# A change to a kernel

A Trainium2 kernel in Tile. Each change is traced through the code before it is run; then its result is given, and at the end why.

## The reference

~~~python
import math
import jax, jax.numpy as jnp
from jax import lax
import numpy as np
D_MODEL = 1024
BATCH = 1
SEQ = 1024
DEPTH = 2
N_A_LAYERS = DEPTH // 2
N_B_LAYERS = DEPTH - N_A_LAYERS
CONV_WIDTH = D_MODEL
CONV_KERNEL = 31
N_HEADS = D_MODEL // 128
HEAD_DIM = 64
V_DIM = 2 * HEAD_DIM
ATTN_WIDTH = N_HEADS * V_DIM
Q_BLOCK = 128
EPS = 1e-6
kernel_name = "yoco_conformer_diffattn_hybrid"
def _rms_norm(x, g):
    xf = x.astype(jnp.float32)
    y = xf * lax.rsqrt(jnp.mean(xf * xf, axis=-1, keepdims=True) + EPS)
    return (y * g.astype(jnp.float32)).astype(x.dtype)
def _layer_norm(x, g, b):
    xf = x.astype(jnp.float32)
    mu = jnp.mean(xf, axis=-1, keepdims=True)
    var = jnp.mean(jnp.square(xf - mu), axis=-1, keepdims=True)
    y = (xf - mu) * lax.rsqrt(var + EPS)
    return (y * g.astype(jnp.float32) + b.astype(jnp.float32)).astype(x.dtype)
def _alibi_slopes():
    i = jnp.arange(1, N_HEADS + 1, dtype=jnp.float32)
    return jnp.exp2(-8.0 * i / N_HEADS)
def _causal_depthwise_conv(u, w, b):
    k = w[:, None, :].astype(u.dtype)
    y = lax.conv_general_dilated(u, k, window_strides=(1,), padding=[(CONV_KERNEL - 1, 0)],
                                 dimension_numbers=("NWC", "WIO", "NWC"),
                                 feature_group_count=u.shape[-1])
    return y + b.astype(u.dtype)
def _conformer_conv_layer(x, g_pre, w_in, w_dw, b_dw, ln_g, ln_b, w_out, g_post):
    h = _rms_norm(x, g_pre)
    u = h @ w_in
    a, b, z = jnp.split(u, 3, axis=-1)
    c = a * jax.nn.sigmoid(b)
    c = _causal_depthwise_conv(c, w_dw, b_dw)
    c = jax.nn.silu(_layer_norm(c, ln_g, ln_b))
    y = (c * jax.nn.silu(z)) @ w_out
    return x + _rms_norm(y, g_post)
def _diff_attention(q, k, v, lam):
    bsz, seq = q.shape[0], q.shape[1]
    nblk = seq // Q_BLOCK
    qb = q.reshape(bsz, nblk, Q_BLOCK, N_HEADS, 2, HEAD_DIM).transpose(1, 0, 2, 3, 4, 5)
    slopes = _alibi_slopes()
    kpos = jnp.arange(seq)
    scale = HEAD_DIM ** -0.5
    def one_block(args):
        qi, blk = args
        qpos = blk * Q_BLOCK + jnp.arange(Q_BLOCK)
        dist = (qpos[:, None] - kpos[None, :]).astype(jnp.float32)
        bias = jnp.where(dist[None] >= 0, -slopes[:, None, None] * dist[None], -jnp.inf)
        s = jnp.einsum("bqhcd,bkhcd->bhcqk", qi, k, preferred_element_type=jnp.float32)
        p = jax.nn.softmax(s * scale + bias[None, :, None], axis=-1)
        attn = p[:, :, 0] - lam * p[:, :, 1]
        return jnp.einsum("bhqk,bkhe->bqhe", attn.astype(v.dtype), v)
    out = lax.map(one_block, (qb, jnp.arange(nblk)))
    return out.transpose(1, 0, 2, 3, 4).reshape(bsz, seq, N_HEADS, V_DIM)
def _diff_attn_layer(x, k, v, layer_idx, g_pre, w_in, lam_p, g_sub, w_out, g_post):
    bsz, seq = x.shape[0], x.shape[1]
    h = _rms_norm(x, g_pre)
    u = h @ w_in
    q = u[..., :2 * N_HEADS * HEAD_DIM].reshape(bsz, seq, N_HEADS, 2, HEAD_DIM)
    z = u[..., 2 * N_HEADS * HEAD_DIM:]
    lam_init = 0.8 - 0.6 * math.exp(-0.3 * layer_idx)
    lp = lam_p.astype(jnp.float32)
    lam = jnp.exp(jnp.sum(lp[0] * lp[1])) - jnp.exp(jnp.sum(lp[2] * lp[3])) + lam_init
    o = _diff_attention(q, k, v, lam)
    o = _rms_norm(o, g_sub) * (1.0 - lam_init)
    o = o.reshape(bsz, seq, ATTN_WIDTH).astype(x.dtype)
    y = (o * jax.nn.silu(z)) @ w_out
    return x + _rms_norm(y, g_post)
def setup_inputs(seed: int = 0) -> dict:
    key = jax.random.key(seed)
    ks = jax.random.split(key, 20)
    D, E, K = D_MODEL, CONV_WIDTH, CONV_KERNEL
    nA, nB = N_A_LAYERS, N_B_LAYERS
    nrm = lambda k, shape, fan: jax.random.normal(k, shape, jnp.float32) * fan ** -0.5
    gain = lambda k, shape: 1.0 + 0.02 * jax.random.normal(k, shape, jnp.float32)
    kv_cols = 2 * N_HEADS * HEAD_DIM + ATTN_WIDTH
    q_cols = 2 * N_HEADS * HEAD_DIM + ATTN_WIDTH
    return {
        "x": jax.random.normal(ks[0], (BATCH, SEQ, D), jnp.float32),
        "a_g_pre": gain(ks[1], (nA, D)),
        "a_w_in": nrm(ks[2], (nA, D, 3 * E), D),
        "a_w_dw": nrm(ks[3], (nA, K, E), K),
        "a_b_dw": 0.02 * jax.random.normal(ks[4], (nA, E), jnp.float32),
        "a_ln_g": gain(ks[5], (nA, E)),
        "a_ln_b": 0.02 * jax.random.normal(ks[6], (nA, E), jnp.float32),
        "a_w_out": nrm(ks[7], (nA, E, D), E),
        "a_g_post": gain(ks[8], (nA, D)),
        "kv_g": gain(ks[9], (D,)),
        "w_kv": nrm(ks[10], (D, kv_cols), D),
        "b_g_pre": gain(ks[11], (nB, D)),
        "b_w_in": nrm(ks[12], (nB, D, q_cols), D),
        "b_lambda": 0.1 * jax.random.normal(ks[13], (nB, 4, HEAD_DIM), jnp.float32),
        "b_g_sub": gain(ks[14], (nB, V_DIM)),
        "b_w_out": nrm(ks[15], (nB, ATTN_WIDTH, D), ATTN_WIDTH),
        "b_g_post": gain(ks[16], (nB, D)),
    }
def reference(x, a_g_pre, a_w_in, a_w_dw, a_b_dw, a_ln_g, a_ln_b, a_w_out, a_g_post,
              kv_g, w_kv, b_g_pre, b_w_in, b_lambda, b_g_sub, b_w_out, b_g_post):
    bsz, seq = x.shape[0], x.shape[1]
    k = v = None
    for l in range(DEPTH):
        if l < N_A_LAYERS:
            x = _conformer_conv_layer(x, a_g_pre[l], a_w_in[l], a_w_dw[l], a_b_dw[l],
                                      a_ln_g[l], a_ln_b[l], a_w_out[l], a_g_post[l])
        else:
            if l == N_A_LAYERS:
                kvh = _rms_norm(x, kv_g) @ w_kv
                k = kvh[..., :2 * N_HEADS * HEAD_DIM].reshape(bsz, seq, N_HEADS, 2, HEAD_DIM)
                v = kvh[..., 2 * N_HEADS * HEAD_DIM:].reshape(bsz, seq, N_HEADS, V_DIM)
            j = l - N_A_LAYERS
            x = _diff_attn_layer(x, k, v, l + 1, b_g_pre[j], b_w_in[j], b_lambda[j],
                                 b_g_sub[j], b_w_out[j], b_g_post[j])
    return x
_drawn_inputs = setup_inputs
def setup_inputs(seed=0):
    import zlib
    import numpy as np
    out = dict(_drawn_inputs(seed))
    spreads = {}
    factors = {'a_g_post': 2.894,
     'kv_g': 3.344,
     'b_g_pre': 3.347,
     'b_lambda': 5.146,
     'b_g_sub': 4.995,
     'b_g_post': 4.947}
    for name, (base, spread) in spreads.items():
        noise = np.random.default_rng([zlib.crc32(name.encode()), seed]).standard_normal(out[name].shape)
        drawn = base * np.exp(spread * noise) if base else spread * noise
        out[name] = __import__('jax').numpy.asarray(drawn.astype(out[name].dtype))
    for name, factor in factors.items():
        out[name] = (out[name] * factor).astype(out[name].dtype)
    return out
~~~

## The kernel

This version passes the check below. Parts that the changes do not touch are left out, as marked.

~~~python
import math
from contextlib import ExitStack
import concourse.bass as bass
import concourse.tile as tile
from concourse import mybir
from concourse.masks import make_identity
from concourse._compat import with_exitstack
F32 = mybir.dt.float32
F32R = mybir.dt.float32r
I32 = mybir.dt.int32
AF = mybir.ActivationFunctionType
ALU = mybir.AluOpType
AX = mybir.AxisListType
PSUM = bass.MemoryType.PSUM
DRAM = bass.MemoryType.DRAM
P = 128
S = 1024
D = 1024
# ... lines 19 to 35 stand in the diff
    def __init__(self, shape, tag=None, phys=None):
        self.shape, self.tag, self.phys = list(shape), tag, phys
        self.lane = None
        self.hist, self.ops, self.left, self.ends = [], set(), 0, {}
    def __getitem__(self, idx):
        idx = idx if isinstance(idx, tuple) else (idx,)
        box = []
        for i, n in enumerate(self.shape):
            s = idx[i] if i < len(idx) else slice(None)
            if isinstance(s, int):
                box.append((s, s + 1))
            else:
                box.append((s.start or 0, n if s.stop is None else s.stop))
        return View(self, box, [lambda ap: ap[idx]],
                    not all(isinstance(s, slice) for s in idx))
    def all(self):
        return self[tuple(slice(None) for _ in self.shape)]
    def ap(self):
        if self.phys is not None:
            return self.phys
        n = math.prod(self.shape[1:])
        ap = self.tag.phys[self.slot][:, :n]
        if len(self.shape) > 2:
            names = "abcde"[: len(self.shape) - 1]
            ap = ap.rearrange(f"p ({' '.join(names)}) -> p {' '.join(names)}",
                              **dict(zip(names, self.shape[1:])))
        return ap
class View:
    def __init__(self, buf, box, steps, _=False):
        self.buf, self.box, self.steps = buf, box, steps
    def _then(self, fn):
        return View(self.buf, self.box, self.steps + [fn])
    def rearrange(self, pat, **kw):
        return self._then(lambda ap: ap.rearrange(pat, **kw))
    def bitcast(self, dt):
        return self._then(lambda ap: ap.bitcast(dt))
# ... lines 72 to 85 left out
    def __init__(self, name, width, bufs, epoch, dtype=F32, space=None):
        self.name, self.width, self.bufs, self.epoch = name, width, bufs, epoch
        self.dtype, self.space = dtype, space
        self.count, self.next = {}, {}
        self.slots = [({}, i) for i in range(bufs)]
        self.phys = None
# ... lines 92 to 102 left out
TUNE = dict(LOOK=0.14, BG=31502, FS=45301, FS0=1201, CS=86770, EV=157158, WT=0.609, CV0=46679,
# ... lines 104 to 176 left out
class Plan:
    def __init__(self, nc):
        self.nc, self.ops, self.tags, self.shift = nc, [], {}, 0
        self.lane, self.gate, self.floor, self.early, self.label = "A", None, 0, False, ""
    def tag(self, name, width, bufs, epoch=None, dtype=F32, space=None):
        self.tags[name] = Tag(name, width, bufs, epoch, dtype, space)
    def tile(self, tag, *shape, lane=None):
        t = self.tags[tag]
        b = Buf([P, *shape], tag=t)
        b.lane = lane or self.lane
        assert math.prod(shape) <= t.width, (tag, shape)
        return b
    def op(self, alts, fn, reads, writes, nbytes=0, gate=None):
        o = Op()
        o.seq = len(self.ops)
        o.shift, o.floor, o.label = self.shift, self.floor, self.label
        o.alts, o.fn, o.args, o.bytes = alts, fn, (reads, writes), nbytes
        o.early = self.early
        o.deps, o.users, o.allocs, o.bufs, o.table, o.soft, o.cols = set(), [], [], set(), None, set(), 128
        if gate is not None:
            o.deps.add(gate)
        for w, views in ((False, reads), (True, writes)):
            for v in views:
# ... lines 200 to 212 left out
                keep = []
# ... lines 214 to 225 left out
    def schedule(self):
# ... lines 227 to 229 left out
        dma = 0.0
# ... lines 231 to 283 left out
        done, order = 0, []
        while done < len(self.ops):
            best = None
            for e in engines:
# ... lines 288 to 309 left out
                if pick is not None:
# ... lines 311 to 314 left out
                    if rush:
                        s, _, pick = min(rush, key=lambda x: x[:2])
# ... lines 317 to 338 left out
            if e == "SP":
                dma = max(s + cost + 650.0, dma) + o.bytes / 360.0
# ... lines 341 to 370 left out
    def emit(self, tc, outer):
# ... lines 372 to 377 left out
        def open_pools(epoch, stack):
            for space in (None, PSUM):
                ts = [t for t in self.tags.values() if t.epoch == epoch and t.space == space]
# ... lines 381 to 385 left out
                for t in ts:
                    t.phys = [pool.tile([P, t.width], t.dtype, name=f"{t.name}_{i}")
# ... lines 388 to 409 left out
    def mm(self, out, pairs, start, stop, cost, gate=None, cols=None):
        k = len(pairs)
        def fn(e, r, w):
            for i in range(k):
                e.matmul(w[0], lhsT=r[2 * i], rhs=r[2 * i + 1], start=start and i == 0,
                         stop=stop and i == k - 1)
        flat = [x for p in pairs for x in p]
        cols = cols or sum(math.prod(b - a for a, b in (y.box if isinstance(y, View) else ((0, P), (0, 1)))[1:])
                   for _, y in pairs)
        out = View(out.buf, out.buf.all().box, out.steps)
        o = self.op([("PE", cost)], fn, flat, [out], 0, gate)
        o.cols = cols * (1 if cost < 400 * k or cols < 200 else 4)
        return o
    def act(self, out, src, func, scale=1.0, bias=0.0, accum=None, psum=False):
        aps = [x for x in (scale, bias) if not isinstance(x, float)]
        cost = 0.833 * out.n + (51 if psum else 93) + 93 * len(aps) + (93 if accum else 0)
        def fn(e, r, w):
            kw = {}
            rest = r[1:]
            kw["scale"] = scale if isinstance(scale, float) else rest.pop(0)
            if not (isinstance(bias, float) and bias == 0.0):
                kw["bias"] = bias if isinstance(bias, float) else rest.pop(0)
            if accum is not None:
                kw["accum_out"] = w[1]
            e.activation(w[0], r[0], func, **kw)
        o = self.op([("ACT", cost)], fn, [src, *aps], [out] + ([accum] if accum else []))
        o.table = {AF.Exp: "exp", AF.Silu: "silu"}.get(func)
        return o
    def copy(self, out, src, psum=False, engines=("ACT",)):
        n = out.n
        cost = {"ACT": 0.833 * n + (51 if psum else 93),
                "DVE": n / (0.96 if psum else 1.92) + 69}
        def fn(e, r, w):
            (e.copy if hasattr(e, "activation") else e.tensor_copy)(w[0], r[0])
        return self.op([(e, cost[e]) for e in engines], fn, [src], [out])
    def tt(self, out, a, b, alu, engines=("DVE",), pool=2.1):
        n = out.n
        cost = {"DVE": n / 0.96 + 69, "POOL": pool * n + 150}
        return self.op([(e, cost[e]) for e in engines],
                lambda e, r, w: e.tensor_tensor(w[0], r[0], r[1], alu), [a, b], [out])
    def ts(self, out, a, s1, s2, o1, o2, fast=False):
        cost = out.n / (1.92 if fast else 0.96) + 69
        sc = [s for s in (s1, s2) if s is not None and not isinstance(s, (int, float))]
        def fn(e, r, w):
            rest = r[1:]
            v = [x if x is None or isinstance(x, (int, float)) else rest.pop(0)
                 for x in (s1, s2)]
            if o2 is None:
                e.tensor_scalar(w[0], r[0], v[0], None, o1)
            else:
                e.tensor_scalar(w[0], r[0], v[0], v[1], o1, o2)
        return self.op([("DVE", cost + 60 * len(sc))], fn, [a, *sc], [out])
    def stt(self, out, a, s, b, o1, o2):
        imm = isinstance(s, float)
        def fn(e, r, w):
            e.scalar_tensor_tensor(w[0], r[0], s if imm else r[2], r[1], o1, o2)
        return self.op([("DVE", out.n / 0.96 + (69 if imm else 129))], fn,
                [a, b] + ([] if imm else [s]), [out])
    def dma(self, out, src, nbytes, gate=None):
# ... lines 469 to 475 stand in the diff
    R = Plan(nc)
    x1_d = Buf([2, P, NT, TH], phys=dr.tile([2, P, NT, TH], F32, name="x1_d"))
# ... lines 478 to 485 stand in the diff
    ones_r = cst.tile([P, P], F32R, name="ones_r")
    nc.vector.tensor_copy(ones_r, ident)
    make_identity(nc, ident)
    warm = cst.tile([P, 1], F32, name="warm")
    nc.vector.memset(warm, 0.0)
    nc.scalar.activation(warm, warm, AF.Exp)
    col_d = cst.tile([P, 1], F32, name="col_d")
    nc.gpsimd.memset(col_d, 1.0 / D)
    col_e = cst.tile([P, 1], F32, name="col_e")
    nc.gpsimd.memset(col_e, 1.0 / P)
    pr = cst.tile([P, C_END], F32, name="pr")
    pr = Buf([P, C_END], phys=pr)
    rn = [Buf([P, TH], phys=cst.tile([P, TH], F32, name=f"rn{t}")) for t in range(2)]
    rt = [Buf([P, 4], phys=cst.tile([P, 4], F32, name=f"rt{t}")) for t in range(2)]
    act = [Buf([P, NT, 2, TH], phys=cst.tile([P, NT, 2, TH], F32R, name=f"act{t}"))
           for t in range(2)]
    R.tag("wraw", 1024, 2)
    R.tag("whl", 2048, 3, dtype=F32R)
    R.tag("tmp", TH, 5)
    R.tag("sm", 4, 24)
    R.tag("sm8", NT, 2)
# ... lines 507 to 526 stand in the diff
        R.tag("vt" + x, 1024, 2 * w - (w == 2), ep, dtype=F32R)
        R.tag("e" + x, w * TH, 5, ep)
        R.tag("at" + x, 1280, w, ep, dtype=F32R)
        R.tag("fx" + x, 1024, 1, ep, dtype=F32R)
        R.tag("dist" + x, w * TH, 1, ep)
        R.tag("og" + x, TH, 2, ep)
# ... lines 533 to 559 stand in the diff
            R.dma(raw[:, ks], src.rearrange("p (k c) -> p k c", c=w)[:, ks], 4 * P * S // parts,
# ... lines 561 to 569 stand in the diff
        cost = 3 * (MM5 if n == TH else MM2)
        for k in range(NT):
            R.mm(out, [(hl[:, w, k, :], a[:, k, x, n0 : n0 + n]) for w, x in THREE],
                 k == 0, k == NT - 1, cost, gate)
    def split(dst, k, src, lo=EITHER):
        R.copy(dst[:, k, 0, :], src)
        R.tt(dst[:, k, 1, :], src, f(dst[:, k, 0, :]), ALU.subtract, lo)
    def rsqrt(v, n, r=None):
        hv, w = (R.tile("sm", n) for _ in range(2))
        r = r or R.tile("sm", n)
        vi, ri = v.all().bitcast(I32), r.all().bitcast(I32)
        R.ts(ri, vi, 1, None, ALU.logical_shift_right, None)
        R.ts(hv.all(), v.all(), -0.5, None, ALU.mult, None)
        R.ts(ri, ri, -1, RSQRT_MAGIC, ALU.mult, ALU.add)
        for _ in range(3):
            R.tt(w.all(), r.all(), r.all(), ALU.mult)
            R.tt(w.all(), w.all(), hv.all(), ALU.mult)
            R.stt(r.all(), w.all(), 1.5, r.all(), ALU.add, ALU.mult)
        return r
    def col_sums(a, colw, tag="o", lane=None):
        m = R.tile(tag, 4, lane=lane)
# ... lines 591 to 593 left out
    def spread(r, dgtag, tag, lane=None):
        cf = R.tile("cf", 2, 4, lane=lane)
        R.copy(cf[:, 0], r, engines=("DVE",))
        R.tt(cf[:, 1], r, f(cf[:, 0]), ALU.subtract)
        dg = R.tile(dgtag, 2, 4, P, lane=lane)
        R.tt(dg.all().rearrange("p x a b -> p (x a) b"),
             ident.unsqueeze(1).to_broadcast([P, 8, P]),
             f(cf.all()).rearrange("p x a -> p (x a)").bc(2, [P, 8, P]), ALU.mult, EITHER)
        rb = R.tile(tag, TH, lane=lane)
        R.mm(rb.all(), [(ones_r, dg[:, x].rearrange("p a b -> p (a b)")) for x in range(2)],
             True, True, 2 * MM5)
        return rb
    def rstd_bc(acc, dgtag, tag, out=None, rcol=None):
        v = R.tile("sm", 4)
        R.ts(v.all(), col_sums(acc, col_d, tag, "S").all(), EPS, None, ALU.add, None)
        rb = spread(rsqrt(v, 4, rcol).all(), dgtag, tag, "S")
        if out is None:
            return rb.all()
        R.copy(out.all(), rb.all(), psum=True)
        return out.all()
    big = ("big0", "big1")
    stat = (("dg0", "pjB"), ("fxa", "pjA"))
# ... lines 616 to 622 stand in the diff
        R.dma(lam.all(), prm[:, C_LAM : C_LAM + 256].rearrange("p (a b c) -> p a b c", a=2, b=2),
              4 * P * 256)
        lv = lam.all()
        R.op([("DVE", 200.0)], lambda e, r, w: e.tensor_tensor(
            w[0], r[0][:, :, 0, :], r[0][:, :, 1, :], ALU.mult), [lv], [prod.all()])
        R.op([("DVE", 200.0)], lambda e, r, w: e.tensor_reduce(w[0], r[0], AX.X, ALU.add),
             [prod.all()], [lsum.all()])
        R.act(lsum.all(), lsum.all(), AF.Exp)
        R.tt(nlam.all(), lsum[:, 1:2], lsum[:, 0:1], ALU.subtract)
        R.ts(nlam.all(), nlam.all(), -LAMBDA_INIT, None, ALU.add, None)
        R.ts(gsub.all(), pr[:, C_GSUB : C_GSUB + 1], 0.5 * (1.0 - LAMBDA_INIT), None, ALU.mult,
             None)
# ... lines 635 to 666 stand in the diff
            else:
                R.tt(terms[k % 2].all(), terms[k % 2].all(), sq.all(), ALU.add, EITHER)
        R.early = False
        R.tt(terms[0].all(), terms[0].all(), terms[1].all(), ALU.add, EITHER)
        rstd_bc(terms[0], "dg0", "o", rn[0])
        params()
# ... lines 673 to 682 stand in the diff
        for k in range(NT):
# ... lines 684 to 764 stand in the diff
        acc = R.tile("acc", TH)
# ... lines 766 to 801 stand in the diff
            last = R.act(y[:, c, :], py.all(), AF.Copy, scale=col(C_GPOST, c), psum=True)
        R.gate = last
        return y, acc
# ... lines 805 to 821 stand in the diff
            R.dma(x1_d[t, :, c, :], y[:, c, :], 4 * P * TH)
        R.label = f"pr{t}"
# ... lines 824 to 830 stand in the diff
            for k in range(NT):
                R.mm(pv[tt // 2][:, tt % 2, :],
                     [(act[t][:, k, x, ts], hv[k // 4][:, w, k % 4, :]) for x, w in THREE],
                     k == 0, k == NT - 1, 3 * MM2, hv[1].done)
        for tt in range(4):
            vo = R.tile("tmp", 2, 2, P)
            R.shift -= TUNE["EV"]
            src = pv[tt // 2][:, tt % 2, :].rearrange("p (j c) -> p j c", j=2)
            hi = vo[:, :, 0, :].bitcast(F32R)
            lo = vo[:, :, 1, :].bitcast(F32R)
            r = rt[t][:, tt : tt + 1]
            R.act(hi, src, AF.Copy, scale=r, psum=True)
            R.stt(lo, src, r, f(hi), ALU.mult, ALU.subtract)
            R.shift += TUNE["EV"]
            R.dma(v_d[2 * hp : 2 * hp + 2, t, :, tt].rearrange("j p u c -> p j u c"), vo.all(),
# ... lines 846 to 852 stand in the diff
        R.shift -= TUNE["EV"]
        R.tt(pz.all(), pz.all(), rn[t].all(), ALU.mult)
        R.act(zs.all(), pz.all(), AF.Tanh, scale=0.5, psum=True)
# ... lines 856 to 890 stand in the diff
    R.gate = gate0
    def make_dist(t):
        BW = (t + 1) * TH
        dist = R.tile("dist" + "ab"[t], BW)
        R.op([("POOL", 1900.0)], lambda e, r, w: e.iota(
            w[0], pattern=[[1, BW]], base=P - BW, channel_multiplier=-1,
            allow_small_or_imprecise_dtypes=True), [], [dist.all()])
        R.op([("POOL", 1300.0)], lambda e, r, w: e.affine_select(
# ... lines 899 to 901 left out
    def halves(c):
        return slice(64 * c, 64 * c + 64), slice(64 - 64 * c, 128 - 64 * c)
    def qkproj(h, t, gates=None):
        R.label = f"qk{t}{h}"
        old, gate = R.gate, None
        if gates is not None:
            R.gate, gate = gates
# ... lines 909 to 915 stand in the diff
        qn = R.tile("tmp", TH)
        R.shift -= TUNE["EV"]
        R.tt(qn.all(), pq.all(), rn[t].all(), ALU.mult)
        for c in range(2):
            own, oth = halves(c)
            R.copy(q_[own, c, :], qn[own])
            R.tt(q_[oth, c, :], qn[own], f(q_[own, c, :]), ALU.subtract, EITHER)
        R.shift += TUNE["EV"]
        ks = []
        if t:
            k_ = R.tile("ks" + x, 2, 2, TH)
# ... lines 927 to 933 stand in the diff
        kn = R.tile("tmp", TH)
        R.shift -= TUNE["EV"]
        R.tt(kn.all(), pk.all(), rn[t].all(), ALU.mult)
        for c in range(2):
            own, oth = halves(c)
            R.copy(k_[own, c, 0, :], kn[own])
            R.tt(k_[own, c, 1, :], kn[own], f(k_[own, c, 0, :]), ALU.subtract, EITHER)
            R.dma(f(k_[oth, c]), f(k_[own, c]), 4 * 64 * 2 * TH)
            if t == 0:
                R.dma(k_d[h, :, c], f(k_[own, c]), 4 * 64 * 2 * TH)
        R.shift += TUNE["EV"]
        ks.append(k_)
        R.gate = old
# ... lines 947 to 949 left out
    def load_head(h, t):
        R.label = f"l{t}{h}"
        x = "ab"[t]
# ... lines 953 to 962 left out
        R.label = f"s{j}{h}"
# ... lines 964 to 1000 left out
    def values(h, j, aw, hf):
        R.label = f"o{j}{h}"
        x = "ab"[j // 2]
        if j % 2 == 0:
            hf.og = R.tile("og" + x, TH)
            hf.sq = R.tile("osq" + x, TH)
        o_ps = R.tile("o", 2 * P)
        for kp in range(j + 1):
# ... lines 1009 to 1021 left out
            for i, (kk, qq) in enumerate(blocks):
                k0 = (2 * kp + kk) * P
# ... lines 1024 to 1034 left out
    def finish(h, t, hf):
        R.label = f"f{t}{h}"
# ... lines 1037 to 1045 left out
        rb = spread(r.all(), "fx" + "ab"[t], "t")
# ... lines 1047 to 1054 left out
    def out_first():
        R.label = "c"
        acc = R.tile("accB", TH)
        for c in range(NT):
            R.label = f"c{c}"
            hw = wprep(wBo[c])
            py = R.tile("pj", TH)
# ... lines 1062 to 1064 left out
            else:
                sq = R.tile("tmp", TH)
                R.act(sq.all(), py.all(), AF.Square, psum=True)
                R.tt(acc.all(), acc.all(), sq.all(), ALU.add)
            ys = R.tile("tmp", TH)
            R.act(ys.all(), py.all(), AF.Copy, scale=col(C_BGPOST, c), psum=True)
            R.dma(y_d[:, c, :], ys.all(), 4 * P * TH)
        rb = rn[0]
# ... lines 1073 to 1076 left out
            ys, x1 = R.tile("tmp", TH), R.tile("tmp", TH)
# ... lines 1078 to 1083 left out
    def out_second(gate):
        R.label = "d"
        G = NT // 2
        hw = []
        for i in range(NT):
            hw.append(wprep(wBo2[i], n_k=2, tag="whl" if i < 3 else "hwC", lo=EITHER))
        R.label = "dx"
        gb = R.tile("gb", D)
        R.dma(gb.all(), gpost, 4 * P * D)
        x1 = act[0]
        x1t = R.tile("x1t", NT, TH)
# ... lines 1095 to 1103 left out
        yg = R.tile("yg", 4, 2, TH)
        ss = R.tile("ssC", 4, 2)
# ... lines 1106 to 1110 left out
        def evac(py, tau, half):
            sq = R.tile("sqC", TH)
            R.act(sq.all(), py.all(), AF.Square, accum=ss[:, tau, half : half + 1], psum=True)
            R.tt(yg[:, tau, half, :], py.all(), gb[:, half * TH : (half + 1) * TH], ALU.mult)
        R.label = "dm"
        py = [R.tile(tag, TH) for tag in ("pj", "pj", "pjC", "pjC")]
# ... lines 1117 to 1124 left out
            p1 = R.tile(("pjC", "pjC", "pj", "pj")[tau], TH)
# ... lines 1126 to 1130 left out
                o = R.tile("yr", TH)
# ... lines 1132 to 1135 left out
    def attention(t, gate=None):
        base = R.shift
        def fill(h):
            lane = R.lane
# ... lines 1140 to 1147 left out
        ats = [R.tile("at" + "ab"[t], 2, 5, P) for _ in range(1 + t)]
        for a in ats:
            R.op([("DVE", 350.0)], lambda e, r, w: e.tensor_scalar(
                w[0], ident.unsqueeze(1).to_broadcast([P, 2, P]), 0.0, None, ALU.mult), [],
                [a[:, :, 0, :]])
# ... lines 1153 to 1178 left out
    R.lane, R.gate = "C", None
    load_act(0)
    R.gate = R.ops[-1]
    R.shift += TUNE["CS"]
    gate2, gate3 = out_first()
    R.shift -= TUNE["CS"]
    R.lane, R.gate = "B", gate1
    attention(1, ends)
    R.gate = gate2
    load_act(1)
    out_second(gate3)
    R.emit(tc, ctx)
    return R
def kernel(x, a_g_pre, a_w_in, a_w_dw, a_b_dw, a_ln_g, a_ln_b, a_w_out, a_g_post, kv_g, w_kv,
           b_g_pre, b_w_in, b_lambda, b_g_sub, b_w_out, b_g_post):
    import numpy as np
    import concourse.bacc as bacc
    from concourse.bass_utils import run_bass_kernel_spmd
    def chan(v):
        return np.asarray(v).reshape(NT, P).T
# ... lines 1199 to 1213 stand in the diff
        "wK": tiles(wkv[:, :D]),
        "wV": np.ascontiguousarray(wv.reshape(NH // 2, 2, P, 8 * P)),
        "wB": tiles(np.asarray(b_w_in)[0]),
        "wBo": tiles(np.asarray(b_w_out)[0]),
        "wBo2": np.ascontiguousarray(
            np.asarray(b_w_out)[0].reshape(4, 2, P, 2, TH).transpose(3, 0, 2, 1, 4).reshape(
                NT, P, 2 * TH)),
        "gpost": np.ascontiguousarray(np.broadcast_to(np.asarray(b_g_post), (P, D))),
    }
    nc = bacc.Bacc("TRN2", target_bir_lowering=False, num_devices=1)
    args = [nc.dram_tensor(n, a.shape, mybir.dt.from_np(a.dtype), kind="ExternalInput").ap()
            for n, a in arrays.items()]
    args.append(nc.dram_tensor("outT", (D, TH), F32, kind="ExternalOutput").ap())
    args.append(nc.dram_tensor("out2", (TH, D), F32, kind="ExternalOutput").ap())
    with tile.TileContext(nc) as tc:
        trunk(tc, *args)
    r = run_bass_kernel_spmd(nc, [arrays], core_ids=[0])
    res = r.results[0]
    return np.concatenate([res["outT"].T, res["out2"]], axis=0)[None]
~~~

## The check

Each version is built for the chip and then run in the instruction-level simulator with its race detector on. The run must end, and the outputs must be finite and agree with the reference within bounds. A version can fail by a data race, a semaphore race, a deadlock, NaN or inf, wrong values, a read of memory that it has not written, or a refusal by the build. The simulator fills memory that was never written with NaN and refuses most reads of bytes that still belong to an earlier tile. Tile gives a tile its slot at its first write; tiles of one tag take their slots in the order in which the code first writes them, while other ready work may be reordered; a deadlock over slots is found when the kernel is built.

## Change 1, to the kernel above

~~~diff
--- before.py
+++ after.py
@@ -19,17 +19,20 @@
 NT = 8
 TH = 512
 KW = 31
-HALO = KW - 1
+PH = 8
+GC = P // PH
+SH = 5
+GB = 4
 NH = 8
 EPS = 1e-6
 LAMBDA_INIT = 0.8 - 0.6 * math.exp(-0.3 * 2)
 MASK = -1e37
 RSQRT_MAGIC = 0x5F3759DF
 THREE = ((0, 0), (0, 1), (1, 0))
-C_GPRE, C_BDW, C_LNG, C_LNB, C_GPOST, C_KVG, C_BGPRE, C_BGPOST = range(0, 64, 8)
-C_GSUB = 64
-C_WDW = 65
-C_END = C_WDW + NT * KW
+C_GPRE, C_LNG, C_LNB, C_GPOST, C_KVG, C_BGPRE, C_BGPOST = range(0, 56, 8)
+C_GSUB = 56
+C_BCV = 57
+C_END = C_BCV + 64
 C_LAM = C_END
 DIRECT = 2
 class Buf:
@@ -469,7 +472,7 @@
         return self.op([("SP", 475.0)], lambda e, r, w: e.dma_start(w[0], r[0]), [src], [out], nbytes,
                        gate)
 @with_exitstack
-def trunk(ctx: ExitStack, tc, xT, prm, wA, wAo, wK, wV, wB, wBo, wBo2, gpost, outT, out2):
+def trunk(ctx: ExitStack, tc, xT, xP, wC, prm, wA, wAo, wK, wV, wB, wBo, wBo2, gpost, outT, out2):
     nc = tc.nc
     cst = ctx.enter_context(tc.tile_pool(name="cst", bufs=1))
     dr = ctx.enter_context(tc.tile_pool(name="dr", bufs=1, space=DRAM))
@@ -478,8 +481,10 @@
     v_d = Buf([NH, 2, P, 4, 2, P], phys=dr.tile([NH, 2, P, 4, 2, P], F32, name="v_d"))
     sz_d = Buf([NH, 2, P, TH], phys=dr.tile([NH, 2, P, TH], F32, name="sz_d"))
     go_d = Buf([2, P, NH, 2, TH], phys=dr.tile([2, P, NH, 2, TH], F32, name="go_d"))
-    sza_d = Buf([NT, P, TH], phys=dr.tile([NT, P, TH], F32, name="sza_d"))
+    ca_d = Buf([NT, P, S], phys=dr.tile([NT, P, S], F32, name="ca_d"))
+    cv_d = Buf([NT, P, S], phys=dr.tile([NT, P, S], F32, name="cv_d"))
     k_d = Buf([NH, 64, 2, 2, TH], phys=dr.tile([NH, 64, 2, 2, TH], F32, name="k_d"))
+    w_d = Buf([4 * NH, P, 2 * S], phys=dr.tile([4 * NH, P, 2 * S], F32, name="w_d"))
     y_d = Buf([P, NT, TH], phys=dr.tile([P, NT, TH], F32, name="y_d"))
     ident = cst.tile([P, P], F32, name="ident")
     nc.gpsimd.memset(ident, 1.0)
@@ -507,20 +512,21 @@
     R.tag("pj", TH, 2, space=PSUM)
     R.tag("t", TH, 1, space=PSUM)
     R.tag("o", TH, 1, space=PSUM)
-    R.tag("big0", NT * (HALO + TH), 1, (0, 0))
-    R.tag("sz0", NT * TH, 1, (0, 0))
-    R.tag("whl0", 2048, 2, (0, 0), dtype=F32R)
-    R.tag("sq0", TH, 3, (0, 0))
-    R.tag("dg0", 1024, 1, (0, 0), dtype=F32R)
-    R.tag("big1", NT * (HALO + TH), 1, (0, 1))
-    R.tag("cv", TH, 2, (0, 1))
-    R.tag("acc", TH, 1, (0, 1))
-    R.tag("pacc", TH, 2, (0, 1))
-    R.tag("prod", TH, 2, (0, 1))
-    R.tag("msum", TH, 1, (0, 1))
-    R.tag("pjA", TH, 2, (0, 1), space=PSUM)
-    R.tag("pjB", TH, 2, (0, 0), space=PSUM)
-    for w, ep in ((1, (1, 1)), (2, (2, 2))):
+    R.tag("wc", GB * SH * P, 2, (0, 0))
+    R.tag("cc", S, 2, (0, 0))
+    R.tag("xq", NT * (P + 4), 2, (0, 0))
+    R.tag("yq", S, 2, (0, 0))
+    R.tag("sz", NT * TH, 2, (1, 1))
+    R.tag("big0", NT * TH, 1, (0, 1))
+    R.tag("dg0", 1024, 1, (0, 1), dtype=F32R)
+    R.tag("big1", NT * TH, 1, (0, 2))
+    R.tag("acc", TH, 1, (0, 2))
+    R.tag("prod", TH, 2, (0, 2))
+    R.tag("xr", TH, 2, (0, 2))
+    R.tag("msum", TH, 2, (0, 1))
+    R.tag("pjA", TH, 2, (0, 2), space=PSUM)
+    R.tag("pjB", TH, 2, (0, 1), space=PSUM)
+    for w, ep in ((1, (2, 2)), (2, (3, 3))):
         x = "ab"[w - 1]
         R.tag("ks" + x, 4 * TH, 2 * w - (w == 2), ep, dtype=F32R)
         R.tag("qs" + x, 2 * TH, 2, ep, dtype=F32R)
@@ -533,27 +539,33 @@
         R.tag("osq" + x, TH, 1, ep)
         R.tag("szt" + x, TH, w, ep)
         R.tag("s" + x, w * TH, 2, ep, space=PSUM)
-    R.tag("accB", TH, 1, (2, 2))
+    R.tag("accB", TH, 1, (3, 3))
     R.tag("cf", 8, 2, dtype=F32R)
-    R.tag("hwC", 2048, 5, (3, 3), dtype=F32R)
-    R.tag("gb", D, 1, (3, 3))
-    R.tag("x1t", 8 * TH, 1, (3, 3))
-    R.tag("yg", 8 * TH, 1, (3, 3))
-    R.tag("ssC", 8, 1, (3, 3))
-    R.tag("sqC", TH, 2, (3, 3))
-    R.tag("yr", TH, 4, (3, 3))
-    R.tag("pjC", TH, 4, (3, 3), space=PSUM)
+    R.tag("hwC", 2048, 5, (4, 4), dtype=F32R)
+    R.tag("gb", D, 1, (4, 4))
+    R.tag("x1t", 8 * TH, 1, (4, 4))
+    R.tag("yg", 8 * TH, 1, (4, 4))
+    R.tag("ssC", 8, 1, (4, 4))
+    R.tag("sqC", TH, 2, (4, 4))
+    R.tag("yr", TH, 4, (4, 4))
+    R.tag("pjC", TH, 4, (4, 4), space=PSUM)
     f = lambda v: v.bitcast(F32)
-    MM5, MM2 = 215.0, 108.5
-    EITHER = ("DVE", "POOL")
+    MM5, MM2 = 231.0, 117.0
+    EITHER = ("DVE",)
     def col(base, k):
         return pr[:, base + k : base + k + 1]
-    def wprep(src, gain=None, n_k=NT, k0=0, tag="whl", lo=("POOL",), parts=1):
+    kept = set()
+    def wprep(src, gain=None, n_k=NT, k0=0, tag="whl", lo=("DVE",), parts=1, keep=None):
         w = S // n_k
         sh, R.shift = R.shift, R.shift - TUNE["WP"]
         lb, R.label = R.label, R.label + "w"
-        raw = R.tile("wraw", n_k, w)
-        hl = R.tile(tag, 2, n_k, w)
+        wl = "W" if R.lane in "BF" and tag == "whl" else R.lane
+        hl = R.tile(tag, 2, n_k, w, lane=wl)
+        if keep is not None and keep in kept:
+            hl.done = R.dma(f(hl.all()).rearrange("p u k c -> p (u k c)"), w_d[keep], 2 * 4 * P * S, R.gate)
+            R.shift, R.label = sh, lb
+            return hl
+        raw = R.tile("wraw", n_k, w, lane=wl)
         n = n_k // parts
         for a in range(0, n_k, n):
             ks = slice(a, a + n)
@@ -561,9 +573,12 @@
                   R.gate)
             if gain is not None:
                 g = gain[0][:, gain[1] + k0 : gain[1] + k0 + n_k].bc(2, [P, n_k, w])
-                R.tt(raw.all(), raw.all(), g, ALU.mult, ("POOL",), 1.665)
+                R.tt(raw.all(), raw.all(), g, ALU.mult)
             R.copy(hl[:, 0, ks], raw[:, ks])
             hl.done = R.tt(hl[:, 1, ks], raw[:, ks], f(hl[:, 0, ks]), ALU.subtract, lo)
+        if keep is not None:
+            kept.add(keep)
+            R.dma(w_d[keep], f(hl.all()).rearrange("p u k c -> p (u k c)"), 2 * 4 * P * S)
         R.shift, R.label = sh, lb
         return hl
     def proj(out, hl, a, n0=0, n=TH, gate=None):
@@ -616,7 +631,6 @@
     nlam = Buf([P, 1], phys=cst.tile([P, 1], F32, name="nlam"))
     gsub = Buf([P, 1], phys=cst.tile([P, 1], F32, name="gsub"))
     def params():
-        R.ts(pr[:, C_WDW:C_END], pr[:, C_WDW:C_END], 0.5, None, ALU.mult, None)
         lam = R.tile("tmp", 2, 2, 64)
         prod = R.tile("tmp", 2, 64)
         lsum = R.tile("sm", 2)
@@ -635,32 +649,32 @@
     cb = [None, None]
     msum = [None, None]
     sz = [None, None]
+    rA = [None, None]
     def start_first():
-        cb[0] = R.tile(big[0], NT, HALO + TH)
-        xh = lambda k: cb[0][:, k, HALO:]
+        cb[0] = R.tile(big[0], NT, TH)
+        xh = lambda k: cb[0][:, k, :]
         def load(k):
-            R.dma(xh(k), xT[k * P : (k + 1) * P, :TH], 4 * P * TH)
+            R.dma(xh(k), xP[k * P : (k + 1) * P, :TH], 4 * P * TH)
         def prep(k):
             R.act(act[0][:, k, 0, :], xh(k), AF.Copy, scale=col(C_GPRE, k))
             R.stt(act[0][:, k, 1, :], xh(k), col(C_GPRE, k), f(act[0][:, k, 0, :]), ALU.mult,
                   ALU.subtract)
         R.early = True
-        R.dma(pr[:, :C_BDW], prm[:, :C_BDW], 4 * P * C_BDW)
+        R.dma(pr[:, :C_LNG], prm[:, :C_LNG], 4 * P * C_LNG)
         load(0)
         prep(0)
         hb = wprep(wA[NT], lo=EITHER, parts=2)
         for k in range(1, 4):
             load(k)
             prep(k)
-        ha = wprep(wA[0], tag="whl0", lo=EITHER, parts=2)
+        ha = wprep(wA[0], lo=EITHER, parts=2)
         for k in range(4, NT):
             load(k)
             prep(k)
-        R.dma(pr[:, C_BDW:], prm[:, C_BDW:C_END], 4 * P * (C_END - C_BDW))
-        R.op([("POOL", 400.0)], lambda e, r, w: e.memset(w[0], 0.0), [], [cb[0][:, :, 0:HALO]])
+        R.dma(pr[:, C_LNG:], prm[:, C_LNG:C_END], 4 * P * (C_END - C_LNG))
         terms = []
         for k in range(NT):
-            sq = R.tile("sq0", TH)
+            sq = R.tile("tmp", TH)
             R.tt(sq.all(), xh(k), xh(k), ALU.mult, EITHER)
             if k < 2:
                 terms.append(sq)
@@ -673,10 +687,11 @@
         return rn[0], hb, ha
     def start_second():
         R.label = "start1"
-        xh = lambda k: cb[1][:, k, HALO:]
+        cb[1] = R.tile(big[1], NT, TH)
+        xh = lambda k: cb[1][:, k, :]
         for k in range(NT):
-            R.dma(xh(k), xT[k * P : (k + 1) * P, TH:], 4 * P * TH)
-        acc = R.tile("sq0", TH)
+            R.dma(xh(k), xP[k * P : (k + 1) * P, TH:], 4 * P * TH)
+        acc = R.tile("acc", TH)
         for k in range(NT):
             sq_add(0, acc, k, xh(k))
         rb = rstd_bc(acc, "dg0", "pjA")
@@ -684,81 +699,74 @@
             R.label = f"x{k}"
             R.stt(xh(k), xh(k), col(C_GPRE, k), rb, ALU.mult, ALU.mult)
             split(act[1], k, xh(k))
-    def ab(t, c, rb=None, hb=None, ha=None):
+    def ab(t, c, cc, hb, ha):
         R.label = f"ab{t}{c}"
-        hb = hb or wprep(wA[NT + c])
-        pb_ = R.tile("pjA" if t else "pj", TH)
+        rb = None if t else rn[0]
+        pb_ = R.tile("pj", TH)
         proj(pb_.all(), hb, act[t])
-        ha = ha or wprep(wA[c], tag="whl" if t else "whl0")
         sg = R.tile("tmp", TH)
         if rb is None:
             R.act(sg.all(), pb_.all(), AF.Tanh, scale=0.5, psum=True)
         else:
             R.tt(sg.all(), pb_.all(), rb.all(), ALU.mult)
             R.act(sg.all(), sg.all(), AF.Tanh, scale=0.5)
-        pa_ = R.tile("pjA" if t else "pjB", TH)
+        pa_ = R.tile("pjA", TH)
         proj(pa_.all(), ha, act[t])
-        R.stt(cb[t][:, c, HALO:], sg.all(), 1.0, pa_.all(), ALU.add, ALU.mult)
+        o = cc[:, t * TH : (t + 1) * TH]
+        R.stt(o, sg.all(), 1.0, pa_.all(), ALU.add, ALU.mult)
         if rb is not None:
-            R.tt(cb[t][:, c, HALO:], cb[t][:, c, HALO:], rb.all(), ALU.mult, EITHER)
-        if t == 0:
-            R.act(cb[1][:, c, 0:HALO], cb[0][:, c, TH : TH + HALO], AF.Copy)
-    def conv(cs, t):
-        R.label = f"cv{t}{cs[0]}"
-        pt, sh = TUNE[f"PT{t}"], TUNE[f"CV{t}"]
-        R.shift += sh
-        accs = {}
-        for c in cs:
-            pacc = R.tile("pacc", TH)
-            accs[c] = pacc.all()
-            for j in range(pt):
-                w = col(C_WDW + c * KW, j)
-                src = cb[t][:, c, j : j + TH]
-                if j == 0:
-                    R.act(pacc.all(), src, AF.Copy, scale=w)
-                else:
-                    pd = R.tile("prod", TH)
-                    R.act(pd.all(), src, AF.Copy, scale=w)
-                    R.tt(pacc.all(), pacc.all(), pd.all(), ALU.add, ("POOL",))
-        R.label = f"cd{t}{cs[0]}"
-        d = [R.tile("cv", TH).all() for _ in cs]
-        for j in range(pt, KW):
-            for i, c in enumerate(cs):
-                w = col(C_WDW + c * KW, j)
-                src = cb[t][:, c, j : j + TH]
-                if j == pt:
-                    R.ts(d[i], src, w, col(C_BDW, c), ALU.mult, ALU.add, fast=True)
-                    continue
-                if j == KW - 1:
-                    R.tt(d[i], d[i], accs[c], ALU.add)
-                R.stt(src if j == KW - 1 else d[i], src, w, d[i], ALU.mult, ALU.add)
-        for c in cs:
+            R.tt(o, o, rb.all(), ALU.mult)
+    def conv(c, cc):
+        R.label = f"cv{c}"
+        R.dma(ca_d[c], cc.all(), 4 * P * S)
+        xq = R.tile("xq", NT, P + 4)
+        R.op([("POOL", 250.0)], lambda e, r, w: e.memset(w[0], 0.0), [], [xq[:, :, 0:4]])
+        for s in range(PH):
+            R.dma(xq[s * GC : (s + 1) * GC, :, 4:],
+                  ca_d[c, :, s * P : (s + 1) * P].rearrange("(g a) n -> a g n", a=GC), 4 * GC * S)
+        yq = R.tile("yq", NT, P)
+        for g0 in range(0, NT, GB):
+            wc = R.tile("wc", GB, SH, P)
+            R.dma(wc.all().rearrange("p a b c -> p (a b c)"),
+                  wC[c * (NT // GB) + g0 // GB], 4 * P * GB * SH * P)
+            ps = R.tile("pjB", GB, P)
+            for i in range(GB):
+                R.mm(ps[:, i, :], [(wc[:, i, m, :], xq[:, g0 + i, 4 - m : 4 - m + P])
+                                   for m in range(SH)], True, True, SH * 4 * P / 2.4,
+                     cols=4 * SH * P)
+            for i in range(GB):
+                R.act(yq[:, g0 + i, :], ps[:, i, :], AF.Identity, scale=0.5,
+                      bias=col(C_BCV, c * NT + g0 + i), psum=True)
+        for s in range(PH):
+            R.dma(cv_d[c, :, s * P : (s + 1) * P].rearrange("(g a) n -> a g n", a=GC),
+                  yq[s * GC : (s + 1) * GC], 4 * GC * S)
+        for t in range(2):
+            R.dma(cb[t][:, c, :], cv_d[c, :, t * TH : (t + 1) * TH], 4 * P * TH)
             if c == 1:
                 msum[t] = R.tile("msum", TH)
-                R.tt(msum[t].all(), cb[t][:, 0, HALO:], cb[t][:, 1, HALO:], ALU.add, EITHER)
+                R.tt(msum[t].all(), cb[t][:, 0, :], cb[t][:, 1, :], ALU.add)
             elif c > 1:
-                R.tt(msum[t].all(), msum[t].all(), cb[t][:, c, HALO:], ALU.add, EITHER)
-        R.shift -= sh
+                R.tt(msum[t].all(), msum[t].all(), cb[t][:, c, :], ALU.add)
     def zproj():
-        sz[0] = R.tile("sz0", NT, TH)
+        for t in range(2):
+            sz[t] = R.tile("sz", NT, TH)
         for c in range(NT):
             R.label = f"z{c}"
             hz = wprep(wA[2 * NT + c])
-            pz = R.tile("pjA", TH)
-            proj(pz.all(), hz, act[0])
-            R.tt(sz[0][:, c, :], pz.all(), rn[0].all(), ALU.mult)
-            R.act(sz[0][:, c, :], sz[0][:, c, :], AF.Silu)
-            pz = R.tile("pjA", TH)
-            proj(pz.all(), hz, act[1])
-            zs = R.tile("tmp", TH)
-            R.act(zs.all(), pz.all(), AF.Silu, psum=True)
-            R.dma(sza_d[c], zs.all(), 4 * P * TH)
-    SPARE = ("cv", "pacc") * 4
+            for t in range(2):
+                pz = R.tile("pjA", TH)
+                proj(pz.all(), hz, act[t])
+                z = sz[t][:, c, :]
+                if t == 0:
+                    R.tt(z, pz.all(), rn[0].all(), ALU.mult)
+                    R.act(z, z, AF.Silu)
+                else:
+                    R.act(z, pz.all(), AF.Silu, psum=True)
     def sq_add(t, acc, k, src, psum=False):
         if k == 0:
             R.act(acc.all(), src, AF.Square, psum=psum)
         else:
-            sq = R.tile("prod" if t else "sq0", TH, lane="S")
+            sq = R.tile("prod", TH, lane="S")
             R.act(sq.all(), src, AF.Square, psum=psum)
             R.tt(acc.all(), acc.all(), sq.all(), ALU.add, EITHER)
     def sq_sum(t, get):
@@ -766,36 +774,47 @@
         for k in range(NT):
             sq_add(t, acc, k, get(k))
         return acc
-    def lnorm(t):
-        R.label = f"ln{t}"
-        mu = R.tile("pjA" if t else "pjB", TH, lane="S")
-        R.mm(mu.all(), [(ones_r.bitcast(F32), msum[t].all())], True, True, 860.0)
+    def lnorm():
+        rb = [None, None]
+        for t in range(2):
+            R.label = f"ln{t}"
+            mu = R.tile("pjB", TH, lane="S")
+            R.mm(mu.all(), [(ones_r.bitcast(F32), msum[t].all())], True, True, 860.0)
+            for c in range(NT):
+                v = cb[t][:, c, :]
+                R.stt(v, mu.all(), -1.0 / D, v, ALU.mult, ALU.add)
+            rb[t] = rstd_bc(sq_sum(t, lambda k: cb[t][:, k, :]), "dg0", "pjB", rn[t])
         for c in range(NT):
-            v = cb[t][:, c, HALO:]
-            R.stt(v, mu.all(), -1.0 / D, v, ALU.mult, ALU.add)
-        rb = rstd_bc(sq_sum(t, lambda k: cb[t][:, k, HALO:]), *stat[t], rn[t])
-        for c in range(NT):
-            R.label = f"ln{t}{c}"
-            v = cb[t][:, c, HALO:]
-            if t == 0:
-                z = sz[0][:, c, :]
-            else:
-                zt = R.tile(SPARE[c], TH)
-                R.dma(zt.all(), sza_d[c], 4 * P * TH)
-                z = zt.all()
-            o = R.tt(v, v, rb, ALU.mult, EITHER)
-            if c == 0:
-                R.gate = o
-            R.act(v, v, AF.Silu, scale=col(C_LNG, c), bias=col(C_LNB, c))
-            R.tt(v, v, z, ALU.mult, EITHER)
-            split(act[t], c, v)
+            for t in range(2):
+                R.label = f"ln{t}{c}"
+                v = cb[t][:, c, :]
+                o = R.tt(v, v, rb[t], ALU.mult)
+                if c == 0 and t == 0:
+                    R.gate = o
+                R.act(v, v, AF.Silu, scale=col(C_LNG, c), bias=col(C_LNB, c))
+                R.tt(v, v, sz[t][:, c, :], ALU.mult)
+        for t in range(2):
+            for c in range(NT):
+                R.label = f"sp{t}{c}"
+                for x in range(2):
+                    dst = act[t][:, c, x, :].rearrange("p (n s) -> p s n", s=PH)
+                    for u in range(2):
+                        src = cb[u][:, c, :].rearrange("p (s n) -> p s n", s=PH // 2)._then(
+                            lambda ap, t=t: ap[:, :, 64 * t : 64 * t + 64])
+                        d = dst._then(lambda ap, u=u: ap[:, 4 * u : 4 * u + 4])
+                        if x == 0:
+                            R.copy(d, src)
+                        else:
+                            hi = f(act[t][:, c, 0, :]).rearrange("p (n s) -> p s n", s=PH)._then(
+                                lambda ap, u=u: ap[:, 4 * u : 4 * u + 4])
+                            R.tt(d, src, hi, ALU.subtract)
     def ymm(t):
         R.label = f"y{t}"
         y = R.tile(big[t], NT, TH)
         acc = R.tile("acc", TH)
         for c in range(NT):
             R.label = f"y{t}{c}"
-            hw = wprep(wAo[c], tag="whl" if t else "whl0")
+            hw = wprep(wAo[c])
             py = R.tile("pjA" if t else ("pj", "pjB")[c % 2], TH)
             proj(py.all(), hw, act[t])
             sq_add(t, acc, c, py.all(), True)
@@ -805,17 +824,13 @@
     def ypost(t, y, acc):
         R.label = f"post{t}"
         rb = rstd_bc(acc, *stat[t], rn[t])
-        x0 = R.tile("sz0", NT, TH, lane="Z") if t == 0 else None
-        xs = []
-        for c in range(NT):
-            xr = R.tile(SPARE[c], TH).all() if t else x0[:, c, :]
-            R.dma(xr, xT[c * P : (c + 1) * P, t * TH : (t + 1) * TH], 4 * P * TH)
-            xs.append(xr)
         acc = R.tile("acc", TH)
         for c in range(NT):
             R.label = f"p{t}{c}"
             R.tt(y[:, c, :], y[:, c, :], rb, ALU.mult, EITHER)
-            R.tt(y[:, c, :], y[:, c, :], xs[c], ALU.add, EITHER)
+            xr = R.tile("xr", TH)
+            R.dma(xr.all(), xT[c * P : (c + 1) * P, t * TH : (t + 1) * TH], 4 * P * TH)
+            R.tt(y[:, c, :], y[:, c, :], xr.all(), ALU.add, EITHER)
             split(act[t], c, y[:, c, :])
             R.label = f"ps{t}{c}"
             sq_add(t, acc, c, y[:, c, :])
@@ -824,7 +839,7 @@
         rstd_bc(acc, *stat[t], rn[t], rt[t])
     def vproj(hp, t):
         R.label = f"v{t}{hp}"
-        hv = [wprep(wV[hp, kh], (pr, C_KVG), 4, 4 * kh) for kh in range(2)]
+        hv = [wprep(wV[hp, kh], (pr, C_KVG), 4, 4 * kh, keep=3 * NH + 2 * hp + kh) for kh in range(2)]
         pv = [R.tile("pj", 2, 2 * P) for _ in range(2)]
         for tt in range(4):
             ts = slice(tt * P, (tt + 1) * P)
@@ -846,7 +861,7 @@
                   4 * P * TH)
     def zbproj(h, t):
         R.label = f"zb{t}{h}"
-        hz = wprep(wB[NH + h], (pr, C_BGPRE))
+        hz = wprep(wB[NH + h], (pr, C_BGPRE), keep=NH + h)
         pz = R.tile("pj", TH)
         proj(pz.all(), hz, act[t])
         zs = R.tile("tmp", TH)
@@ -856,35 +871,21 @@
         R.stt(zs.all(), zs.all(), 1.0, pz.all(), ALU.add, ALU.mult)
         R.shift += TUNE["EV"]
         R.dma(sz_d[h, t], zs.all(), 4 * P * TH)
-    pairs = [(0, 1), (2, 3), (4, 5), (6, 7)]
     R.floor = 1 << 30
     rb0, *first = start_first()
     R.floor = len(R.ops)
-    cb[1] = R.tile(big[1], NT, HALO + TH)
-    for i in range(4):
-        for c in pairs[i]:
-            ab(0, c, rb0, *(first if c == 0 else ()))
-        if i == 0:
-            start_second()
-        if i:
-            conv(pairs[i - 1], 0)
-    conv(pairs[3], 0)
-    R.lane = "Z"
-    R.shift += TUNE["ZS"]
+    start_second()
+    for c in range(NT):
+        R.label = f"w{c}"
+        hb, ha = first if c == 0 else (wprep(wA[NT + c]), wprep(wA[c]))
+        cc = R.tile("cc", S)
+        for t in range(2):
+            ab(t, c, cc, hb, ha)
+        conv(c, cc)
     zproj()
-    R.shift -= TUNE["ZS"]
-    R.lane = "A"
-    lnorm(0)
+    lnorm()
     ypost(0, *ymm(0))
     gate0 = R.gate
-    R.gate = None
-    R.lane = "Z"
-    for c in range(NT):
-        ab(1, c)
-    R.lane = "A"
-    for i in range(4):
-        conv(pairs[i], 1)
-    lnorm(1)
     ypost(1, *ymm(1))
     gate1 = R.gate
     R.lane = "B"
@@ -909,7 +910,7 @@
         x = "ab"[t]
         gq = R.tile("sm8", NT)
         R.ts(gq.all(), pr[:, C_BGPRE : C_BGPRE + NT], 0.125 * 2.0 ** (h + 1), None, ALU.mult, None)
-        hq = wprep(wB[h], (gq, 0))
+        hq = wprep(wB[h], (gq, 0), keep=h)
         q_ = R.tile("qs" + x, 2, TH)
         pq = R.tile("pj", TH)
         proj(pq.all(), hq, act[t], gate=gate)
@@ -927,7 +928,7 @@
             for side in halves(0):
                 R.dma(f(k_[side]), k_d[h], 4 * P * 2 * TH)
             ks.append(k_)
-        hk = wprep(wK[h], (pr, C_KVG))
+        hk = wprep(wK[h], (pr, C_KVG), keep=2 * NH + h)
         k_ = R.tile("ks" + x, 2, 2, TH)
         pk = R.tile("pj", TH)
         proj(pk.all(), hk, act[t])
@@ -1199,15 +1200,30 @@
     def tiles(w):
         w = np.asarray(w).reshape(NT, P, -1, P)
         return np.ascontiguousarray(w.transpose(2, 1, 0, 3).reshape(w.shape[2], P, NT * P))
-    taps = np.asarray(a_w_dw)[0].reshape(KW, NT, P).transpose(2, 1, 0).reshape(P, NT * KW)
+    taps = np.asarray(a_w_dw)[0]
+    wc = np.zeros((NT, NT, PH, GC, SH, PH, GC), np.float32)
+    tc_ = taps.reshape(KW, NT, NT, GC)
+    a_ = np.arange(GC)
+    for m in range(SH):
+        for r in range(PH):
+            for s in range(PH):
+                d = PH * m + r - s
+                if 0 <= d < KW:
+                    wc[:, :, s, a_, m, r, a_] = tc_[KW - 1 - d]
+    wc = wc.reshape(NT, NT // GB, GB, P, SH * P).transpose(0, 1, 3, 2, 4)
+    bcv = np.asarray(a_b_dw)[0].reshape(64, GC).T
+    bcv = np.broadcast_to(bcv, (PH, GC, 64)).reshape(P, 64)
     lam = np.broadcast_to(np.asarray(b_lambda)[0].reshape(1, 256), (P, 256))
     prm = np.ascontiguousarray(np.concatenate(
-        [chan(a_g_pre), chan(a_b_dw), chan(a_ln_g), chan(a_ln_b), chan(a_g_post), chan(kv_g),
-         chan(b_g_pre), chan(b_g_post), np.asarray(b_g_sub).reshape(P, 1), taps, lam], axis=1))
+        [chan(a_g_pre), chan(a_ln_g), chan(a_ln_b), chan(a_g_post), chan(kv_g),
+         chan(b_g_pre), chan(b_g_post), np.asarray(b_g_sub).reshape(P, 1), bcv, lam], axis=1))
     wkv = np.asarray(w_kv)
     wv = wkv[:, D:].reshape(2, 4, P, NH // 2, 2 * P).transpose(3, 0, 2, 1, 4)
     arrays = {
         "xT": np.ascontiguousarray(np.asarray(x)[0].T),
+        "xP": np.ascontiguousarray(
+            np.asarray(x)[0].T.reshape(D, S // PH, PH).transpose(0, 2, 1).reshape(D, S)),
+        "wC": np.ascontiguousarray(wc.reshape(NT * (NT // GB), P, GB * SH * P)),
         "prm": prm,
         "wA": tiles(np.asarray(a_w_in)[0]),
         "wAo": tiles(np.asarray(a_w_out)[0]),
~~~

### Trace

1. Hunks in order.
- Constants: `HALO` goes; `PH=8, GC=16, SH=5, GB=4` arrive; `C_LNG=8`, `C_GSUB=56`, `C_BCV=57`, `C_END=121`.
- `trunk` gains `xP, wC`; DRAM gains `ca_d, cv_d, w_d` and loses `sza_d`.
- Tags: `wc, cc, xq, yq` (0,0), `sz` (1,1), `xr`; `big0, dg0, msum, pjB` (0,1); `big1, acc, prod, pjA` (0,2); later epochs move up one. `sq0`, `whl0` go.
- `wprep`: lane "W", `keep` cache in `w_d`, Pool work moves to DVE.
- `params`: tap halving removed.
- `start_first`, `start_second`: load `xP`; squares use `tmp`/`acc`.
- `ab` writes `cc`; `conv` becomes matmuls through `ca_d, xq, wc, pjB, yq, cv_d`.
- `zproj` fills two `sz`; `lnorm` handles both halves and un-permutes into `act`.
- `ymm`, `ypost` (`xr`), `keep=` at four call sites, new main order, host arrays.

2. Arguments and parameters. `arrays` runs xT, xP, wC, prm, wA, matching the signature. `prm` columns: 7×8=56, `b_g_sub` at 56, `bcv` 57..120, `lam` at 121=`C_LAM`. The two DMAs `pr[:, :C_LNG]` and `pr[:, C_LNG:]` cover 0..120, and `prep` reads only columns 0..7, loaded first.

3. Convolution arithmetic. `xP` column s·128+n holds token 8n+s. `xq[s*16+a, g, 4+n] = ca_d[c, g*16+a, s*128+n]`; eight DMAs cover partitions 0..127, columns 4..131, and the memset covers 0..3, so nothing unwritten is read.
The rhs `xq[:, g, 4-m : 4-m+128]` at column n is token 8(n−m)+s. Output partition (r,a) is token 8n+r, so the lag is 8m+r−s = `d`, with tap `tc_[KW-1-d]`, as the causal reference needs. Lag 30 at r=0 needs m=4, s=2, inside `SH=5`. At n=0, m=4 the read is column 0, zero.

4. Host `wc`. In `wc[:, :, s, a_, m, r, a_]`, s, a_, m, r, a_ are adjacent indices, so the result is (8,8,16), equal to `tc_[k]`. The transpose gives (c, g0/4, P, i, m·128+…), matching tile `wc` [GB,SH,P]. `bcv[(r,a), c*8+g]` is channel c·128+g·16+a: for c=7, g=7 column 57+63=120, the last. `scale=0.5` replaces the removed halving and leaves the bias unscaled, since ACTIVATE computes scale·in+bias.

5. Do four groups in one `pjB` bank clash? Each `R.mm(ps[:, i, :], ..., True, True)` emits its five matmuls in one `fn`. The Trainium skill, PSUM — Partial Sum Buffer, says a start clears the bank's bits but not its data, and that matmuls complete in program order. Group i is finished before group i+1 clears. `mm` widens the write box to the whole buffer, so each ACT read follows all four groups. Operands are fp32 SBUF on both sides, with 128 output columns.

6. DRAM round trip. `ca_d[c]` is written before the eight reads and `cv_d[c]` before two reads; both are `Buf`s over Tile DRAM tiles, with boxes fixed by `[c, :, s*P:(s+1)*P]` before `rearrange`. The SBUF sides keep partitions in dim 0. The load into `cb[t][:, c, :]` overwrites `xh(c)` after `prep`, the squares and `split` have read it. `msum[t]` is first written at c=1 from blocks 0 and 1, both loaded by then; two are live with `bufs` 2.

7. Un-permute. Token 512t+8n'+s has n=64t+n' and sits in `cb[s//4]` at column (s%4)·128+64t+n'. `src` is `cb[u]` viewed "p (s n)" with s=4 and sliced `64*t:64*t+64`; `d` is `act[t]` viewed "p (n s)" with s=8 and sliced `4*u:4*u+4`. Both are [P,4,64] and agree: t=1, u=1, s=7, n'=63 gives column 3·128+127=511 and token 1023. The lambdas bind `t`, `u` by default. Both x=0 copies precede the x=1 subtractions. `ymm(0)` takes `big0` only once `cb[0]` is read for both t, and those reads need no big slot. `ypost` adds `xT` in natural order.

8. Scaling. Half 0 holds gain-only data and applies `rn[0]` in `ab` and `zproj`; half 1 is normalised in `start_second`. `lnorm` overwrites `rn[t]` after `zproj` in trace order, and later `rstd_bc` calls overwrite it after the `rb[t]` reads.

9. Can `tmp` (5 slots) starve? `terms` holds two, and the remaining squares rotate through three; `params` takes two more after `terms[1]` is freed. `acc` (1 slot): each user is read by `col_sums` before the next is taken. `whl` (3 slots): `hb, ha` live two at a time. The slot logic is in left-out lines.

10. Cache. Keys: q 0..7, z 8..15, k 16..23, v 24+2hp+kh ≤ 31, under 32. The cached content does not depend on t. The store is traced on first use, and the load at the second follows it on `w_d[keep]`. `hl.done` is set on both paths.

11. PSUM space. Global: `pj` 2, `t` 1, `o` 1. Epochs 0 and 1 add `pjA` 2 and `pjB` 2, total 8. Epoch 2 has `pjA` 2 and `sa` 2, total 8.

12. SBUF, KiB per partition. Global: `act` 64, `rn` 4, `wraw` 8, `whl` 24, `tmp` 10, small items about 2.5, so 112.5. Range (0,2): 16+2+4+4=26. Range (0,1): 16+4+4=24. Epoch 0: `wc` 20, `cc` 8, `xq` 8.25, `yq` 8, giving 206.75 against about 208.
In bytes: act 65536, rn 4096, wraw 8192, whl 24576, tmp 10240, ident and ones_r 1024, pr 512, sm 24×32=768, sm8 64, cf 64, seven small tiles about 224 gives 115296. Adding 26624, 24576 and 45312 gives 211808, against about 212,800 usable (about 208 KiB per the Trainium skill, SBUF — State Buffer): about 1,000 bytes spare.
Epoch 1: 115296+51200+32768 fits. Epoch 2: 26 KiB plus the "a" tags, which lose the old halo, `cv`, `pacc` and gain `xr`.

13. `stat[1]` still names `fxa`, now epoch (2,2), with `pjA`. `ypost(1)` therefore finishes in epoch 2 and touches `big1, acc, prod, xr, pjA`, all (0,2). `ymm(0)` uses `pjB` and `big0`, epoch 1. `ypost(0)` uses `dg0`, epoch 1. `ymm(1)` needs `acc` after `ypost(0)`'s second `acc` is read, which needs no epoch-2 tag. The pool opening code and the lane handling for "W" are left out.

14. Legality of new operands. `R.tt(d, src, hi)` has both inputs at partition 0 and writes F32R as `split` requires. `R.tt(z, pz, rn[0])` has one PSUM input. The Pool memset targets SBUF. DMAs into F32R tiles go through `f(...)`, so no cast runs on SP. `col_sums` with tag `pjB` and then `spread` take two slots, after `mu` has been read by the eight `stt`.

15. Weighing. No printed line gives a certain fault. The nearest risks are the SBUF margin of about 1,000 bytes in epoch 0 and slot order in the unprinted scheduler. The riskiest new access is the strided un-permute into `act[t]`, closed by `ap[:, :, 64 * t : 64 * t + 64]` against `ap[:, 4 * u : 4 * u + 4]`. The forecast is a pass.

Verdict before the run: it passes the check (chance of passing: 66 in 100).

### Result

The version passed the check.

## Why change 1 passed

A near version gave wrong values:

~~~text
output 0 (1, 1024, 1024): relative error 1.069e+00 (under 2e-2 is asked for); farthest at (0, 231, 570): -20.921472549438477 for 16.444259643554688
~~~

From that version to this one:

~~~diff
--- before.py
+++ after.py
@@ -801,5 +801,5 @@
                     for u in range(2):
                         src = cb[u][:, c, :].rearrange("p (s n) -> p s n", s=PH // 2)._then(
-                            lambda ap: ap[:, :, 64 * t : 64 * t + 64])
+                            lambda ap, t=t: ap[:, :, 64 * t : 64 * t + 64])
                         d = dst._then(lambda ap, u=u: ap[:, 4 * u : 4 * u + 4])
                         if x == 0:
~~~

The change most easily breaks where `lnorm` turns phase-ordered columns back into token order. Column s·128+n of `xP` holds token 8n+s, so `act[t]` must take columns `64 * t : 64 * t + 64` of every phase from both `cb[u]`.

The rule comes from the code. `_then` only appends a function to `steps`, and the ops run at `R.emit(tc, ctx)`, after `lnorm` has returned. A lambda that reads `t` freely sees its last value, 1. The line `lambda ap, t=t: ap[:, :, 64 * t : 64 * t + 64]` fixes `t` when the view is made.

The near version lacks `t=t`. There `act[0]` receives columns 64..127 of each phase, which are tokens 512..1023, so tokens 0..511 get the wrong input to `ymm(0)` while the residual from `xT` stays their own. The shapes stay [P,4,64] and every byte read was written, so the failure can only show in the values: relative error 1.069e+00, farthest at (0, 231, 570), a token of the first half. The second half attends to those keys and values and is likely wrong too; the message does not show it. The pass is a simulator result; a chip run is not run.

The trace in hindsight. Step 7 decided it: it mapped token 512t+8n'+s to its column and noted that the lambdas bind `t` and `u` by default, the line the near version lacks.

One clause of step 12 is wrong as worded: the "a" tags keep their sizes, and it is the (0,2) range beside them that loses the halo, `cv`, `pacc` and `msum` and gains `xr`. Step 12's sum for epoch 0 holds: 115296+26624+24576+45312 = 211808, leaving about 1,000 of about 212,800.

Steps 6, 9, 10, 12 and 13 rested on left-out lines (dependency tracking, slots, pool opening, lane "W"); step 12's small-tile sizes were estimates. The pass settles that epoch 0 fits in SBUF, that slots do not deadlock, and that the `w_d` cache is ordered in the simulator.

To carry over. In a kernel that records views and ops as lambdas and runs them later at emit, check that every lambda made inside a loop and run only at emit has the loop variables it reads bound when it is made, as defaults or as parameters of a helper; a free one takes the last value and can give well-shaped, finite, wrong data.
